# A change to a kernel

A Trainium2 kernel in Tile. Each change is traced through the code before it is run; then its result is given, and at the end why.

## The inputs

From the reference program:

~~~python
D_MODEL = 2048
BATCH = 1
SEQ = 256
DEPTH = 1
N_FOX_HEADS = 8
FOX_HEAD_DIM = D_MODEL // 16
FOX_WIDTH = N_FOX_HEADS * FOX_HEAD_DIM
N_MLSTM_HEADS = 4
MLSTM_V_DIM = D_MODEL // 8
MLSTM_QK_DIM = MLSTM_V_DIM // 2
MLSTM_WIDTH = N_MLSTM_HEADS * MLSTM_V_DIM
MLSTM_QK_WIDTH = N_MLSTM_HEADS * MLSTM_QK_DIM
MIX_WIDTH = FOX_WIDTH + MLSTM_WIDTH
CONV_WIDTH = 4
D_FF = ((8 * D_MODEL // 3 + 255) // 256) * 256
Q_BLOCK = 128
MLSTM_CHUNK = 64
N_ADA = 9
ALPHA = (2 * DEPTH) ** 0.25
BETA = (8 * DEPTH) ** -0.25
LN_EPS = 1e-5
COL_FOX_Q = 0
COL_FOX_K = COL_FOX_Q + FOX_WIDTH
COL_FOX_V = COL_FOX_K + FOX_WIDTH
COL_FOX_F = COL_FOX_V + FOX_WIDTH
COL_MLSTM_Q = COL_FOX_F + N_FOX_HEADS
COL_MLSTM_K = COL_MLSTM_Q + MLSTM_QK_WIDTH
COL_MLSTM_V = COL_MLSTM_K + MLSTM_QK_WIDTH
COL_MLSTM_I = COL_MLSTM_V + MLSTM_WIDTH
COL_MLSTM_F = COL_MLSTM_I + N_MLSTM_HEADS
COL_MLSTM_O = COL_MLSTM_F + N_MLSTM_HEADS
IN_WIDTH = COL_MLSTM_O + MLSTM_WIDTH
_drawn_inputs = setup_inputs
def setup_inputs(seed: int = 0) -> dict:
    key = jax.random.key(seed)
    ks = jax.random.split(key, 24)
    f32 = jnp.float32
    def nrm(k, shape, s):
        return jax.random.normal(k, shape, f32) * s
    D = D_MODEL
    return {
        'x': nrm(ks[0], (BATCH, SEQ, D), 1.0),
        'c': nrm(ks[1], (BATCH, D), 1.0),
        'w_ada': nrm(ks[2], (DEPTH, D, N_ADA * D), 0.1 * D ** -0.5),
        'b_ada': nrm(ks[3], (DEPTH, N_ADA * D), 0.01),
        'ffn1_w_in': nrm(ks[4], (DEPTH, D, 2 * D_FF), D ** -0.5),
        'ffn1_w_out': nrm(ks[5], (DEPTH, D_FF, D), BETA * D_FF ** -0.5),
        'ln1_g': 1.0 + nrm(ks[6], (DEPTH, D), 0.05),
        'ln1_b': nrm(ks[7], (DEPTH, D), 0.02),
        'w_in': nrm(ks[8], (DEPTH, D, IN_WIDTH), D ** -0.5),
        'fox_f_bias': jnp.linspace(1.0, 6.0, N_FOX_HEADS, dtype=f32)[None, :] + nrm(ks[9], (DEPTH, N_FOX_HEADS), 0.1),
        'mlstm_conv_w': nrm(ks[10], (DEPTH, CONV_WIDTH, 2 * MLSTM_QK_WIDTH), CONV_WIDTH ** -0.5),
        'mlstm_conv_b': nrm(ks[11], (DEPTH, 2 * MLSTM_QK_WIDTH), 0.02),
        'mlstm_i_bias': nrm(ks[12], (DEPTH, N_MLSTM_HEADS), 0.1),
        'mlstm_f_bias': jnp.linspace(3.0, 6.0, N_MLSTM_HEADS, dtype=f32)[None, :] + nrm(ks[13], (DEPTH, N_MLSTM_HEADS), 0.1),
        'mlstm_norm_g': 1.0 + nrm(ks[14], (DEPTH, MLSTM_WIDTH), 0.05),
        'w_out': nrm(ks[15], (DEPTH, MIX_WIDTH, D), BETA * MIX_WIDTH ** -0.5),
        'ln2_g': 1.0 + nrm(ks[16], (DEPTH, D), 0.05),
        'ln2_b': nrm(ks[17], (DEPTH, D), 0.02),
        'ffn2_w_in': nrm(ks[18], (DEPTH, D, 2 * D_FF), D ** -0.5),
        'ffn2_w_out': nrm(ks[19], (DEPTH, D_FF, D), BETA * D_FF ** -0.5),
        'ln3_g': 1.0 + nrm(ks[20], (DEPTH, D), 0.05),
        'ln3_b': nrm(ks[21], (DEPTH, D), 0.02),
    }
def setup_inputs(seed=0):
    import zlib
    import numpy as np
    out = dict(_drawn_inputs(seed))
    spreads = {}
    factors = {'b_ada': 5.098,
     'mlstm_conv_b': 7.331,
     'mlstm_i_bias': 200.0,
     'mlstm_norm_g': 6.076,
     'ln2_b': 2.802,
     'ln3_b': 2.772}
    for name, (base, spread) in spreads.items():
        noise = np.random.default_rng([zlib.crc32(name.encode()), seed]).standard_normal(out[name].shape)
        drawn = base * np.exp(spread * noise) if base else spread * noise
        out[name] = __import__('jax').numpy.asarray(drawn.astype(out[name].dtype))
    for name, factor in factors.items():
        out[name] = (out[name] * factor).astype(out[name].dtype)
    return out
~~~

## The kernel

This version passes the check below. Parts that the changes do not touch are left out, as marked.

~~~python
from contextlib import ExitStack, nullcontext
import concourse.bass as bass
import concourse.tile as tile
from concourse import mybir
from concourse._compat import with_exitstack
F32 = mybir.dt.float32
F32R = mybir.dt.float32r
AF = mybir.ActivationFunctionType
ALU = mybir.AluOpType
AX = mybir.AxisListType
PSUM = bass.MemoryType.PSUM
P = 128
T = 256
D = 2048
KD = D // P
DFF = 5632
KF = DFF // P
ALPHA = 2.0 ** 0.25
EPS = 1e-5
NFH = 8
NMH = 4
MV = 256
C_FQ, C_FK, C_FV = 0, 1024, 2048
C_MQ, C_MK, C_MV, C_MO = 3080, 3592, 4104, 5136
QK_SCALE = 128.0 ** -0.5
NEG = -1.0e30
class Rows:
    def __init__(self, sizes, tile_of):
        self.parts = []
        for i, n in enumerate(sizes):
            first = sum(sizes[:i])
            self.parts.append((first, first + n, tile_of(i, n)))
    def __getitem__(self, key):
        p, k, t = key
        a, b = (k.start, k.stop) if isinstance(k, slice) else (k, k + 1)
        first, tile_ = next((f, x) for f, e, x in self.parts if f <= a and b <= e)
        return tile_[p, slice(a - first, b - first) if isinstance(k, slice) else k - first, t]
# ... lines 38 to 45 left out
):
    nc = tc.nc
    V, S, G_, PE, SP = nc.vector, nc.scalar, nc.gpsimd, nc.tensor, nc.sync
    cst = ctx.enter_context(tc.tile_pool(name="cst", bufs=1))
    wp = ctx.enter_context(tc.tile_pool(name="wp", bufs=1))
    def gap(pool, nbytes, name):
        pool.tile([P, nbytes // 4], F32, tag=name, name=name)
    wp.tile([P, 4, 520], F32, tag="raw", bufs=3, name="raw_place")
    gap(wp, 320, "gap_hi")
    wp.tile([P, 1024], F32R, tag="hi", bufs=6, name="hi_place")
    wp.tile([P, 10], F32, tag="sums", bufs=4, name="sums_place")
    wp.tile([P, 2, 3], F32, tag="nm", bufs=4, name="nm_place")
    wp.tile([P, 1024], F32R, tag="lo", bufs=6, name="lo_place")
    ap = ctx.enter_context(tc.tile_pool(name="ap", bufs=1))
    sm = ctx.enter_context(tc.tile_pool(name="sm", bufs=2))
    pm = ctx.enter_context(tc.tile_pool(name="pm", bufs=5, space=PSUM))
    pa = ctx.enter_context(tc.tile_pool(name="pa", bufs=3, space=PSUM))
    def mm_tile(name):
        return pm.tile([P, 512], F32, tag="mm", name=name)
    def aux_tile(name):
        return pa.tile([P, 512], F32, tag="aux", name=name)
    ident = cst.tile([P, P], F32, name="ident")
# ... lines 68 to 70 left out
    tri = ap.tile([P, 2 * P], F32, tag="acc", name="tri")
# ... lines 72 to 74 left out
    trir = cst.tile([P, 2 * P], F32R, name="trir")
# ... lines 76 to 78 left out
    crow = ap.tile([KD, P], F32, tag="araw", bufs=3, name="crow")
    SP.dma_start(crow, c[0].rearrange("(k p) -> k p", p=P))
    res = cst.tile([P, 2, D], F32, name="res")
    for a in range(2):
        SP.dma_start(res[:, a, :], x[0, a * P:(a + 1) * P, :])
    csil = cst.tile([P, KD], F32, name="csil")
# ... lines 85 to 87 left out
    bcol = cst.tile([P, 9, KD], F32, name="bcol")
    mhalf = cst.tile([P, 8], F32, name="mhalf")
    G_.memset(mhalf, -0.5)
    def load_bcol():
        brow = ap.tile([72, 2, P], F32, tag="acc", name="brow")
        SP.dma_start(brow, b_ada[0].rearrange("(h r p) -> r h p", h=2, p=P))
        bps = aux_tile("bps")
        for i in range(2):
            PE.transpose(bps[:, i * 72:(i + 1) * 72], brow[:, i, :], ident[:72, :72])
        V.tensor_copy(bcol.rearrange("p v k -> p (v k)"), bps[:, :144])
        for v in (1, 4, 7):
            V.tensor_scalar_add(bcol[:, v, :], bcol[:, v, :], 1.0)
    gbias = cst.tile([P, 16], F32, name="gbias")
    hcol = cst.tile([P, 8, 6], F32, name="hcol")
    def load_mixer_smalls():
        hrow = ap.tile([6, 1024], F32, tag="acc", name="hrow")
# ... lines 104 to 114 left out
    def split(src, hi, lo):
        S.copy(hi, src)
        V.tensor_tensor(out=lo, in0=src, in1=hi.bitcast(F32), op=ALU.subtract)
    scsh = cst.tile([P, 9, KD], F32, name="scsh")
    gate = cst.tile([P, D], F32, name="gate")
    def pair_cols(v, j):
        return w_ada[0, :, v * D:(v + 2) * D].rearrange("k (v n) -> k v n", v=2)[:, :, j * 512:(j + 1) * 512]
    def ada_acc(acc, raw, k):
        if k == 0:
            ins = V.tensor_scalar_mul(acc, raw, csil[:, k:k + 1])
        else:
            ins = V.scalar_tensor_tensor(out=acc, in0=raw, scalar=csil[:, k:k + 1], in1=acc,
                                         op0=ALU.mult, op1=ALU.add)
        tc.keep_in_program_order(ins)
    def ada_rows(acc, src, tag):
        for k in range(KD):
            raw = ap.tile([P, 1024], F32, tag="araw", bufs=3, name=f"ar{tag}_{k}")
            SP.dma_start(raw.rearrange("p (v n) -> p v n", v=2), src[k * P:(k + 1) * P])
            landing.append((step_no[0], acc, raw, k))
            yield PAUSE if k == KD - 1 else None
    def ada_sum(acc, tag):
        parts = [ap.tile([P, 1024], F32R, tag="araw", bufs=3, name=f"a{t}{tag}") for t in ("hi", "lo")]
        split(acc, *parts)
        for _ in range(2):
            yield
        for i in range(2):
            bc = aux_tile(f"bc{tag}_{i}")
            for h in range(2):
                PE.matmul(bc, onesr, parts[h][:, i * 512:(i + 1) * 512], start=h == 0, stop=h == 1)
            yield bc
    def ada_pair(v, j):
        tag = f"{v}_{j}"
        acc = ap.tile([P, 1024], F32, tag="acc", name=f"acc{tag}")
        yield from ada_rows(acc, pair_cols(v, j), tag)
        def columns():
            yield
            js = slice(j * 4, (j + 1) * 4)
            ats = [aux_tile(f"at{tag}_{i}") for i in range(2)]
            for i in range(8):
                PE.transpose(ats[i // 4][:, i % 4 * P:(i % 4 + 1) * P], acc[:, i * P:(i + 1) * P], ident)
            yield
            for i in range(2):
                V.tensor_reduce(out=scsh[:, v + i, js], in_=ats[i].rearrange("p (k n) -> p k n", k=4), axis=AX.X,
                                op=ALU.add)
            cs = scsh[:, v:v + 2, js]
            V.tensor_tensor(out=cs, in0=cs, in1=bcol[:, v:v + 2, js], op=ALU.add)
        yield columns()
    def ada_gate(v, j, s):
        tag = f"{v}_{j}"
        c0 = v * D + j * 1024
        acc = ap.tile([P, 1024], F32, tag="acc", name=f"acc{tag}")
        yield from ada_rows(acc, w_ada[0, :, c0:c0 + 1024].rearrange("k (v n) -> k v n", v=2), tag)
        def columns():
            gs = gate[:, j * 1024:(j + 1) * 1024]
            G_.dma_start(gs, b_ada[0:1, c0:c0 + 1024].to_broadcast([P, 1024]))
            bcs = ada_sum(acc, tag)
            for _ in range(2):
                yield next(bcs)
            for i in range(2):
                g = gs[:, i * 512:(i + 1) * 512]
                V.scalar_tensor_tensor(out=g, in0=next(bcs), scalar=1.0, in1=g, op0=ALU.add, op1=ALU.add)
                if s != 1.0:
                    V.tensor_scalar_mul(g, g, s)
        yield columns()
    PAUSE, STARTED, ENDED = 1, 2, 3
    ada = {"left": [], "rows": None, "ends": None, "beside": 0, "done": 0, "owed": 0, "all": False}
    landing, step_no = [], [0]
    def add_landed(lag=0):
        while landing and landing[0][0] + lag <= step_no[0]:
            ada_acc(*landing.pop(0)[1:])
    def end_columns():
        if ada["ends"] and next(ada["ends"], 0) == 0:
            ada["ends"] = None
            ada["done"] += 1
    def next_row():
        if not ada["rows"]:
            if not ada["left"]:
                return ENDED
            ada["all"] = False
            ada["rows"] = ada["left"].pop(0)
        got = next(ada["rows"])
        if got in (None, PAUSE):
            ada["all"] = got == PAUSE
            return got
        ada.update(ends=got, rows=None, beside=0)
        next(got)
        return STARTED
    def pump(n, lag=1):
        step_no[0] += 1
        add_landed(lag - ada["all"])
        end_columns()
        ada["owed"] = min(ada["owed"] + n, 4 - lag)
        while ada["owed"] >= 1 and len(landing) < 1 + lag and not (ada["ends"] and ada["beside"]):
            if landing and ada["all"]:
                break
            got = next_row()
            if got == ENDED:
                break
            if got != STARTED:
                ada["owed"] -= 1
                ada["beside"] += 1
            if got == PAUSE:
                break
    def need(n):
        while ada["done"] < n:
            add_landed()
            if ada["ends"]:
                end_columns()
            else:
                next_row()
    def inv_root(dst, vv):
        G_.tensor_tensor(out=dst, in0=vv, in1=mhalf[:, :vv.shape[-1]], op=ALU.pow)
    def together(*gens):
        gens = list(gens)
        while gens:
            gens = [g for g in gens if next(g, 0) is None]
    def row_std(mv, rs, st, tag):
        V.bn_aggr(mv, st)
        yield
        V.tensor_scalar_add(mv[:, 1:2], mv[:, 1:2], EPS)
        yield
        inv_root(rs, mv[:, 1:2])
        yield
    def small(n, tag, name):
        return (wp if tag == "sums" else sm).tile([P, n], F32, tag=tag, bufs=4, name=name)
    def stat_tile(tag):
        return sm.tile([P, 4, 6], F32, tag="st", bufs=6, name=f"st_{tag}")
    seq = [0]
    def ntag():
        seq[0] += 1
        return str(seq[0])
    modulated, high = [None], [None]
    def behind(ins):
        return tc.issue_after(ins.ins) if ins else nullcontext()
    def modulate_both(v, j, rs, xT):
        xf = npool.tile([P, 4, T], F32, tag="xf", name=f"xf{ntag()}")
# ... lines 251 to 270 left out
    def modulate_tile(v, a, k0, nk, rs, xT, xs=None, mean=None):
        ts_ = slice(a * P, (a + 1) * P)
        n = npool.tile([P, nk * P], F32, tag="n", bufs=2, name=f"n_{ntag()}")
# ... lines 274 to 283 left out
        xf = npool.tile([P, nk, P], F32, tag="xf" if xs is None else "xe", bufs=2 if xs is None else 6,
# ... lines 285 to 296 left out
        hi, lo = (x[:, k0:k0 + nk, ts_] for x in xT)
        S.copy(hi, xf)
        yield V.tensor_tensor(out=lo, in0=xf, in1=hi.bitcast(F32), op=ALU.subtract)
    def new_xT(tag):
        return (xp.tile([P, KD, T], F32R, name=f"xhi_{tag}"), xp.tile([P, KD, T], F32R, name=f"xlo_{tag}"))
    emptied = []
    def behind_copies(copies):
        return tc.issue_after(copies[-1].ins) if copies else nullcontext()
    def load_w(src, nk, w, name, place=None, copies=()):
        raw = wp.tile([P, nk, w], F32, tag="raw", bufs=3, name=f"raw_{name}")
        SP.dma_start(raw, src.rearrange("(k p) n -> p k n", p=P))
        h = nk // 2 if nk * w <= 2048 else nk // 4
        for q in range(nk // h):
# ... lines 310 to 315 left out
            hi = wp.tile([P, h, w], F32R, tag="hi", bufs=6, name=f"hi_{name}{q}")
            lo = wp.tile([P, h, w], F32R, tag="lo", bufs=6, name=f"lo_{name}{q}")
# ... lines 318 to 321 left out
    def mm3(o, ah, al, bh, bl, start, stop):
        PE.matmul(o, ah, bh, start=start, stop=False)
        PE.matmul(o, ah, bl, start=False, stop=False)
        return PE.matmul(o, al, bh, start=False, stop=stop)
    def cols_form_a(src, c0, outs, xT, name, npump, halves=(0, 1), copies=()):
        xhi, xlo = xT
        for kh in halves:
            for k8, hi, lo in load_w(src[kh * 1024:(kh + 1) * 1024, c0:c0 + 256], 8, 256, f"{name}_{kh}",
                                     copies=copies if kh else ()):
                k = kh * 8 + k8
                for f in range(2):
                    fs = slice(f * P, (f + 1) * P)
                    mm3(outs[f], hi[:, fs], lo[:, fs], xhi[:, k, :], xlo[:, k, :],
                        k == 8 * halves[0], k == 8 * halves[-1] + 7)
            npump()
    def ffn_in(w, xT, hT, j0, tag, npump):
        for j in range(j0, DFF // 256):
            ps = [mm_tile(f"gu_{tag}{j}_{f}") for f in range(2)]
            for gu in range(2):
                cols_form_a(w, gu * DFF + j * 256, [p[:, gu * T:(gu + 1) * T] for p in ps], xT,
                            f"{tag}i{j}_{gu}", npump)
            for f in range(2):
                sg = sm.tile([P, T], F32, tag="sg", bufs=2, name=f"sg_{tag}{j}_{f}")
                S.activation(sg, ps[f][:, :T], AF.Silu)
                V.tensor_tensor(out=hT[:, 2 * j + f, :], in0=sg, in1=ps[f][:, T:], op=ALU.mult)
    def out_proj(w, rows, nk, tag, npump, finish, before=None, turn=0, nheld=3, spare=None):
        st = [stat_tile(f"{tag}{a}") for a in range(2)]
        col = 0
        late = []
        def catch_up(n):
            while n and late:
                if next(late[0], 0) == 0:
                    late.pop(0)
                else:
                    n -= 1
        for width in (1024, 512, 512):
            nb, kn = width // 512, 2048 // width
            nu = nk // kn
            ps = {(a, b): mm_tile(f"o_{tag}{col}{a}{b}") for b in range(nb) for a in range(2)}
            lastg = col + width == D
            held, kept, last, half = [], [], [], {}
            def products(a, args, k0=turn, k1=(turn - 1) % nk, outs=ps, c=0, w=512):
                ts_ = slice(a * P, (a + 1) * P)
                for k, hh, hl, hi, lo in args:
                    for b in range(nb):
                        bs = slice(b * 512 + c, b * 512 + c + w)
                        mm = mm3(outs[a, b][:, c:c + w], hh[:, ts_], hl[:, ts_], hi[:, bs], lo[:, bs],
                                 k == k0, k == k1)
                return mm
            def last_products(a):
                half[a, 0] = mm_tile(f"oh_{tag}{a}")
                args = held[:-kn] + (kept if a else []) + held[-kn:]
                k0 = args[0][0] if a and kept and nu == nheld + 1 else None
                body, end = args[:-4], args[-4:]
                ends = end[0][0], end[-1][0]
                with tc.issue_after(last[0].ins) if a else nullcontext():
                    products(a, body, k0, None)
                    products(a, end, None, ends[1], w=256)
                    last.append(products(a, end, *ends, outs=half, c=256, w=256))
            def add_up(a, ps=ps, col=col, bs=range(nb), half=half):
                for b in bs:
                    c0 = col + b * 512
                    cs = slice(c0, c0 + 512)
# ... lines 385 to 389 left out
                    if half:
# ... lines 391 to 394 left out
                        yield
                    V.bn_stats(st[a][:, c0 // 512, :], r)
                    yield
            for i in range(nu):
# ... lines 399 to 408 left out
                for kk, hi, lo in load_w(w[u * kn * P:(u + 1) * kn * P, col:col + width], kn, width,
                                         f"{tag}o{col}_{u}", place):
                    arg = (u * kn + kk, *hs[kk], hi, lo)
                    if keep:
                        products(0, [arg])
                        kept.append(arg)
                    elif lastg and i >= nu - nheld or not lastg and i == nu - 1:
                        held.append(arg)
                    else:
                        for a in range(2):
                            products(a, [arg])
                if not lastg and i == nu - 1:
                    late += [add_up(a, bs=(b,)) for b in range(nb) for a in range(2)]
                    products(0, held)
                    catch_up(2)
                    products(1, held)
                elif nu > 4:
                    catch_up(2)
                elif not lastg:
                    catch_up(3)
                if not lastg or i < nu - 4:
                    npump()
            if lastg:
                catch_up(99)
                add_landed()
                finish(last_products, add_up, st)
            else:
                col += width
    def ln_params(g, b, tag):
        lg = lnp.tile([P, D], F32, tag="lg", name=f"lg_{tag}")
        lb = lnp.tile([P, D], F32, tag="lb", name=f"lb_{tag}")
        SP.dma_start(lg, g.to_broadcast([P, D]))
        SP.dma_start(lb, b.to_broadcast([P, D]))
        return lg, lb
    def ln_affine(a, rs, mv, lgb, sums, sq):
        for h in range(2):
            cs = slice(h * (D // 2), (h + 1) * (D // 2))
            r = res[:, a, cs]
            V.scalar_tensor_tensor(out=r, in0=r, scalar=mv[:, 0:1], in1=lgb[0][:, cs],
                                   op0=ALU.subtract, op1=ALU.mult)
            yield
        for i, (c0, c1) in enumerate(((0, 512), (512, 1280), (1280, 2048))):
            r = res[:, a, c0:c1]
            V.scalar_tensor_tensor(out=r, in0=r, scalar=rs, in1=lgb[1][:, c0:c1], op0=ALU.mult, op1=ALU.add,
                                   accum_out=sums[:, i:i + 1])
            if i == 0:
# ... lines 455 to 469 left out
        V.tensor_tensor(out=s[6], in0=s[6], in1=s[8], op=ALU.add)
        yield 1
        G_.tensor_tensor(out=s[6], in0=s[6], in1=s[9], op=ALU.add)
        inv_root(out_[:, 0:1], s[6])
        G_.tensor_tensor(out=out_[:, 1:2], in0=s[5], in1=out_[:, 0:1], op=ALU.mult)
        yield
    def boundary(products, add_up, st, lgb, v, tag, xT, entry, nk):
        mv, rs, sums, mr = ([small(n, t, f"{t}_{tag}{a}") for a in range(2)]
                            for n, t in ((2, "mv"), (1, "rs"), (10, "sums"), (2, "mr")))
        xs = {}
        sq = ap.tile([P, 1024], F32, tag="araw", bufs=3, name=f"sq_{tag}")
        with tc.manual_schedule(engines={mybir.EngineType.DVE}):
            products(0)
            products(1)
            for _ in add_up(0):
                pass
            together(row_std(mv[0], rs[0], st[0], f"{tag}a0"))
            aff = [ln_affine(a, rs[a], mv[a], lgb, sums[a], sq) for a in range(2)]
            lns = [ln_stats(mr[a], sums[a], f"{tag}m{a}") for a in range(2)]
            for _ in aff[0]:
                pass
            together(lns[0])
            together(lns[0])
            m = [[modulate_tile(v, a, k, 2, mr[a], xT, xs if k < 6 else None, None if a + k else sums[0][:, 5:6]) for k in range(0, 8, 2)]
                 + [modulate_tile(v, a, k, 2, mr[a], xT) for k in range(8, nk, 2)] for a in range(2)]
            m0, m1 = m
            next(m0[0])
            next(m0[1])
            for _ in add_up(1):
                pass
            together(row_std(mv[1], rs[1], st[1], f"{tag}a1"))
            next(m0[0])
            next(aff[1])
            next(m0[2])
            next(aff[1])
            next(m0[1])
            next(aff[1])
            next(m0[2])
            next(aff[1])
            next(aff[1])
            together(lns[1])
            next(m0[0])
            next(m0[1])
            together(lns[1])
            next(m1[0])
            next(m1[1])
            next(m1[0])
            next(m1[2])
            next(m1[1])
            next(m1[2])
            for i in range(3, len(m0)):
                next(m0[i])
                next(m1[i])
                next(m0[i])
                next(m1[i])
                if i == 3:
                    for b in (m0[2], *m1[:3]):
                        next(b)
                for b in (m0[i], m1[i]):
                    next(entry, None)
                    last = next(b)
        return last, mr, xs
    def to_out(products, add_up, st, lgb):
        mv, rs = ([small(n, t, f"{t}_last{a}") for a in range(2)] for n, t in ((2, "mv"), (1, "rs")))
        with tc.manual_schedule(engines={mybir.EngineType.DVE}):
            products(0)
            products(1)
            def first(a, j):
                r = res[:, a, j * 1024:(j + 1) * 1024]
                V.scalar_tensor_tensor(out=r, in0=r, scalar=mv[a][:, 0:1], in1=lgb[0][:, j * 1024:(j + 1) * 1024],
                                       op0=ALU.subtract, op1=ALU.mult)
            def second(a, c0, c1):
                r = res[:, a, c0:c1]
                V.scalar_tensor_tensor(out=r, in0=r, scalar=rs[a], in1=lgb[1][:, c0:c1], op0=ALU.mult, op1=ALU.add)
                SP.dma_start(out[0, a * P:(a + 1) * P, c0:c1], r)
            for a in range(2):
                for _ in add_up(a):
                    pass
                together(row_std(mv[a], rs[a], st[a], f"last{a}"))
                for j in range(2):
                    first(a, j)
# ... lines 551 to 554 left out
    def cols_1024(raws, xs, split_, load, ps, xT, npump, u0, u1, before=None):
        for a in range(2):
            for u, raw in enumerate(raws):
                for q in range(2):
                    k = 2 * u + q
                    for b in range(2):
                        PE.matmul(ps[a, b], xs[a, k], raw(q, b), start=k == 2 * u0, stop=False)
        if raws:
            npump()
        for u in range(u0 + len(raws), u1):
            if before:
                before(u)
            for k, hi, lo in split_.get(u) or load(u):
                outs = [(ps[a, b], slice(a * P, (a + 1) * P), slice(b * 512, (b + 1) * 512))
                        for a in range(2) for b in range(2)]
                if raws and k == 2 * (u0 + len(raws)):
                    for xs_, w in ((xT[0], hi), (xT[1], hi), (xT[0], lo)):
                        for o, ts_, bs in outs:
                            PE.matmul(o, xs_[:, k, ts_], w[:, bs], start=False, stop=False)
                    continue
                for o, ts_, bs in outs:
                    mm3(o, xT[0][:, k, ts_], xT[1][:, k, ts_], hi[:, bs], lo[:, bs],
                        k == 2 * u0, k == 2 * u1 - 1)
            if not raws or u < u1 - 1:
                npump()
    def entry_of(load, got, u0, u1):
        for u in range(u0, u1):
            got[u] = []
            for item in load(u):
                got[u].append(item)
                yield
    R_F, R_IN, R_OUT, R_MX, R_A, R_B = 1.25, 1.2, 1.1, 1.5, 1.2, .6
    NP = 2
    right = dict(side="right")
    def at(rate):
        return lambda: pump(rate)
    hp = tc.alloc_tile_pool(name="hp1", bufs=1)
    hT = Rows([8, 8, 4, KF - 20], lambda i, n: hp.tile([P, n, T], F32, tag=f"hT{i}", name=f"hT1_{i}"))
    h0 = [hp.tile([P, 2, T], F32R, name=f"h0_{i}") for i in range(2)]
    xp = tc.alloc_tile_pool(name="xp1", bufs=1, **right)
    npool = tc.alloc_tile_pool(name="np1", bufs=1, **right)
    xT = new_xT("f1")
    W1 = ffn1_w_in[0]
    def first_ada(j, ws=iter(())):
        src = pair_cols(0, j)
        if j % 2:
            acc = ap.tile([P, 2, 512], F32, tag="acc", name=f"acc0_{j}")
        else:
            acc = gate[:, :1024].rearrange("p (v n) -> p v n", v=2)
        for kk in range(8):
            if kk in (2, 5, 7):
                raws = []
                for h in range(2):
                    k = 2 * kk + h
                    raw = ap.tile([P, 2, 512], F32, tag="araw", bufs=3, name=f"ar0_{j}_{k}")
                    SP.dma_start(raw, src[k * P:(k + 1) * P])
                    raws.append(raw)
            else:
                raw = wp.tile([P, 2, 2, 512], F32, tag="raw", bufs=3, name=f"ar0_{j}_{kk}")
                for h in range(2):
                    k = 2 * kk + h
                    SP.dma_start(raw[:, h], src[k * P:(k + 1) * P])
                raws = [raw[:, h] for h in range(2)]
            with behind(modulated[0]):
                for h in range(2):
                    k = 2 * kk + h
                    if k < KD - 1:
                        ada_acc(acc, raws[h], k)
                    else:
                        for b in range(2):
                            bs = slice(b * 256, (b + 1) * 256)
                            ada_acc(acc[:, :, bs], raws[h][:, :, bs], k)
            if kk == 5:
                mb = modulate_both(0, j, rs0, xT)
# ... lines 629 to 633 left out
        def column(q):
            for v in range(2):
                PE.transpose(cps[q][:, v * P:(v + 1) * P], acc[:, v, q * P:(q + 1) * P], ident)
            cs = scsh[:, 0:2, q:q + 1]
            V.tensor_reduce(out=cs, in_=cps[q][:, :2 * P].rearrange("p (v n) -> p v n", v=2), axis=AX.X, op=ALU.add)
            V.tensor_tensor(out=cs, in0=cs, in1=bcol[:, 0:2, q:q + 1], op=ALU.add)
# ... lines 640 to 653 left out
    def ada_stream():
        rows = []
        for r in range(3 * KD + 2):
# ... lines 657 to 659 left out
            if r < 3 * KD:
                j, k = 1 + r // KD, r % KD
                if k == 0:
                    sums0[j] = (ap.tile([P, 2, 512], F32, tag="acc", name=f"acc0_{j}") if j % 2 else
                                gate[:, :1024].rearrange("p (v n) -> p v n", v=2))
                raw = ap.tile([P, 2, 512], F32, tag="araw", bufs=3, name=f"ar0_{j}_{k}")
# ... lines 666 to 669 left out
    def columns0(j):
        acc, js = sums0[j], slice(4 * j, 4 * j + 4)
        cps = aux_tile(f"cp{j}"), mm_tile(f"cq{j}")
        for i in range(8):
            PE.transpose(cps[i // 4][:, i % 4 * P:(i % 4 + 1) * P], acc[:, i // 4, i % 4 * P:(i % 4 + 1) * P], ident)
        for v in range(2):
            V.tensor_reduce(out=scsh[:, v, js], in_=cps[v].rearrange("p (k n) -> p k n", k=4), axis=AX.X, op=ALU.add)
        V.tensor_tensor(out=scsh[:, 0:2, js], in0=scsh[:, 0:2, js], in1=bcol[:, 0:2, js], op=ALU.add)
    NS = 12
    def first_part(f0, f1):
        if f0 < KF:
            return hT[:, f0:f1, :]
        return gate[:, 1024 + (f0 - KF) * T:1024 + (f1 - KF) * T].rearrange("p (f t) -> p f t", t=T)
    def first_w(j, i):
        c0 = (i % 2) * DFF + i // 2 * 512
        for k, hi, lo in load_w(W1[j * 512:(j + 1) * 512, c0:c0 + 512], 4, 512, f"s{j}_{i}"):
            yield 4 * j + k, hi, lo
    held = {}
    def first_in(j, n, i, ws, middle=None):
        gu, q = i % 2, i // 2
        f0 = 2 * NS * gu + 4 * q
        old = held.pop(i, None)
        pss = old or [mm_tile(f"s{j}_{i}_{b}") for b in range(2)]
        hold = n == NS - 1 and j < 3
        first, last = old is None, 4 * j + 3
        ws = list(ws)
        for h in range(2):
            if h and middle:
                middle()
            for k, hi, lo in ws:
                for b, ps in enumerate(pss):
                    fs = slice((2 * b + h) * P, (2 * b + h + 1) * P)
                    mm = mm3(ps[:, h * T:(h + 1) * T], hi[:, fs], lo[:, fs], xT[0][:, k, :], xT[1][:, k, :],
                             first and h == 0 and k == 4 * j, not hold and h == 1 and k == last)
        if hold:
            held[i] = pss
# ... lines 706 to 719 left out
    def flat(x):
        return x.rearrange("p f t -> p (f t)")
    done_in = set()
    def order_of(j):
        return [i % NS for i in range(NS - j, 2 * NS - j)]
    ws, fence0 = [], []
    def first_ws():
        raw = wp.tile([P, 4, 512], F32, tag="raw", bufs=3, name="raw_first")
        for k in range(4):
            SP.dma_start(raw[:, k, :], W1[k * P:(k + 1) * P, :512])
        parts = [[wp.tile([P, 2, 512], F32R, tag=t, bufs=6, name=f"{t}_first{h}") for h in range(2)]
# ... lines 731 to 733 left out
        def highs():
            for k, hi, lo in ws:
                yield S.copy(hi, raw[:, k, :])
        def lows():
            for k, hi, lo in ws:
                yield V.tensor_tensor(out=lo, in0=raw[:, k, :], in1=hi.bitcast(F32), op=ALU.subtract)
# ... lines 740 to 745 left out
    def pinned(ins):
        tc.keep_in_program_order(ins)
    for a in range(2):
        xs = small(10, "sums", f"sums_x{a}")
        G_.memset(xs[:, 3:4], EPS)
        pinned(S.activation(sq, res[:, a, :], AF.Identity, accum_out=xs[:, 0:1]))
        pinned(S.mul(xs[:, 1:2], xs[:, 0:1], -1.0 / D))
        pinned(S.activation(sq, res[:, a, :], AF.Square, bias=xs[:, 1:2], accum_out=xs[:, 2:3]))
        pinned(S.activation(mvx[a][:, 1:2], xs[:, 2:3], AF.Identity, bias=xs[:, 3:4], scale=1.0 / D))
        inv_root(rs0[a][:, 0:1], mvx[a][:, 1:2])
        G_.tensor_tensor(out=rs0[a][:, 1:2], in0=xs[:, 1:2], in1=rs0[a][:, 0:1], op=ALU.mult)
    for i in range(8):
        next(fa)
# ... lines 759 to 766 left out
    for j in range(4):
        for n, i in enumerate(order_of(j)):
# ... lines 769 to 783 left out
            with behind(fence0[-1] if second else None):
                fence0.append(first_in(j, n, i, w, (lambda: columns0(j + 1)) if n == 10 and j < 3 else None))
            if j == 3 and n > 2:
                pump(R_F)
    npool.release()
    ffn_in(W1, xT, hT, NS, "f1", at(R_IN))
    xp.release()
    lnp = tc.alloc_tile_pool(name="ln1", bufs=1, **right)
    lgb = ln_params(ln1_g, ln1_b, "1")
    for t in ("hhi", "hlo"):
        lnp.tile([P, 2, T], F32R, tag=t, bufs=6, name=f"{t}_place")
    gap(lnp, 320, "gap_h")
    need(2)
    W = w_in[0]
    def mo_raw(u):
        raw = wp.tile([P, 2, 1024], F32, tag="raw", bufs=3, name=f"raw_mo{u}")
        SP.dma_start(raw, W[u * 256:(u + 1) * 256, C_MO:C_MO + 1024].rearrange("(k p) n -> p k n", p=P))
        return lambda q, b: raw[:, q, b * 512:(b + 1) * 512]
    def mo_load(u):
        for k, hi, lo in load_w(W[u * 256:(u + 1) * 256, C_MO:C_MO + 1024], 2, 1024, f"mo_{u}"):
            yield 2 * u + k, hi, lo
    ent = {}
    def finish1(products, add_up, st):
        need(6)
        hp.release()
        ent["xp"] = tc.alloc_tile_pool(name="xp2", bufs=1)
        gap(ent["xp"], 640, "gap_x")
        ent["np"] = tc.alloc_tile_pool(name="np2", bufs=1)
        ent["f"] = (products, add_up, st)
    def h_rows(k):
        if first:
            hhi, hlo = first.pop()
        else:
            hhi = lnp.tile([P, 2, T], F32R, tag="hhi", bufs=6, name=f"hh{ntag()}")
            hlo = lnp.tile([P, 2, T], F32R, tag="hlo", bufs=6, name=f"hl{ntag()}")
        split(hT[:, k:k + 2, :], hhi, hlo)
        return [(hhi[:, q, :], hlo[:, q, :]) for q in range(2)]
    first = [h0]
    def spare_of(hp, hT, h0, tag):
        def spare():
            ws = [hp.tile([P, 4, 512], F32R, tag=f"hT{i}", name=f"kept{tag}{i}") for i in range(2)]
            hs = hp.tile([P, 4, T], F32R, tag="hT2", name=f"kept{tag}2")
            free = [h0, (hs[:, 0:2, :], hs[:, 2:4, :])]
            def rows_(k):
                hi, lo = free.pop(0)
                split(hT[:, k:k + 2, :], hi, lo)
                return [(hi[:, q, :], lo[:, q, :]) for q in range(2)]
            return lambda k: (ws[0][:, k, :], ws[1][:, k, :]), rows_
        return spare
    out_proj(ffn1_w_out[0], h_rows, KF, "f1", at(R_OUT), finish1, spare=spare_of(hp, hT, h0, "1"))
    xp, npool = ent["xp"], ent["np"]
    xT = new_xT("mx")
    raws = [mo_raw(u) for u in range(3)]
    mow = {}
    fence, _, xs = boundary(*ent["f"], lgb, 3, "1", xT, entry_of(mo_load, mow, 3, 6), KD)
    lnp.release()
    mps = {(a, b): mm_tile(f"mo{a}{b}") for a in range(2) for b in range(2)}
    with tc.issue_after(fence.ins):
        cols_1024(raws, xs, mow, mo_load, mps, xT, at(R_MX), 0, 8)
    npool.release()
    xhi, xlo = xT
    mx = tc.alloc_tile_pool(name="mx", bufs=1, **right)
    yF = mx.tile([P, NFH, T], F32, tag="yF", name="yF")
    def m_tile(name, dt=F32):
        return mx.tile([P, 2, MV + 2], dt, tag="m", bufs=9, name=name)
    yM = [m_tile(f"yM{h}") for h in range(NMH)]
    og = [m_tile(f"og{h}") for h in range(NMH)]
    mask2 = mx.tile([P, 2 * P], F32, name="mask2")
# ... lines 852 to 856 left out
    def advance(n):
        for g in list(side):
            if n == 0:
                break
            got = next(g, 0)
            if got == 0:
                side.remove(g)
            else:
                n -= got is not True
    def until(names):
        while not done.issuperset(names):
            advance(NP)
    def step():
        pump(R_MX, 2)
        advance(NP)
    def wait(names):
        while not done.issuperset(names):
            yield True
    def cols_form_b(c0, col, ws, use, name):
# ... lines 876 to 878 left out
        for u in range(4):
            for k4, hi, lo in load_w(W[u * 512:(u + 1) * 512, c0 + col:c0 + col + cb[-1]], 4, cb[-1],
                                     f"{name}{col}_{u}", copies=copies if u else ()):
                k = u * 4 + k4
                for a in range(2):
                    ts_ = slice(a * P, (a + 1) * P)
                    for b in range(len(ws)):
                        bs = slice(cb[b], cb[b + 1])
                        mm3(ps[a, b][:, :ws[b]], xhi[:, k, ts_], xlo[:, k, ts_], hi[:, bs], lo[:, bs],
                            k == 0, k == KD - 1)
            step()
        for b in range(len(ws)):
            for a in range(2):
                use(col + cb[b], a, ps[a, b], ws[b])
    def log_sigmoid(dst, src):
        ab = sm.tile([P, 2, 12], F32, tag="ab", bufs=1, name="ab")
        V.scalar_tensor_tensor(out=ab, in0=src, scalar=-1.0, in1=src, op0=ALU.mult, op1=ALU.max)
        S.activation(ab, ab, AF.Exp, scale=-1.0)
        S.activation(ab, ab, AF.Ln, bias=1.0)
        V.tensor_scalar_min(dst, src, 0.0)
        V.tensor_tensor(out=dst, in0=dst, in1=ab, op=ALU.subtract)
    def cumsum_col(dst, lf, n, tag):
        ps = aux_tile(f"cc_{tag}")
        PE.matmul(ps[:, 0:n], triu1[:, :P], lf[:, 0, :], start=True, stop=True)
        PE.matmul(ps[:, n:2 * n], ones, lf[:, 0, :], start=True, stop=False)
        PE.matmul(ps[:, n:2 * n], triu1[:, :P], lf[:, 1, :], start=False, stop=True)
        V.tensor_copy(dst, ps[:, :2 * n].rearrange("p (a n) -> p a n", a=2))
    def form_a_pair(ca, cb, name):
        ps = [mm_tile(f"pr_{name}{i}") for i in range(2)]
        copies = emptied[-1:]
        cols_form_a(W, ca, [p[:, :T] for p in ps], xT, f"{name}a", step, copies=copies)
        cols_form_a(W, cb, [p[:, T:] for p in ps], xT, f"{name}b", step)
        return ps
    gz = mx.tile([P, 2, 16], F32, name="gz")
    def use_fv(col, a, ps, w):
        wv = min(w, 1024 - col)
        emptied.append(S.copy(yF[:, col // P:(col + wv) // P, a * P:(a + 1) * P],
                              ps[:, :wv].rearrange("p (h n) -> p h n", n=P)))
        if wv < w:
            V.tensor_tensor(out=gz[:, a, 0:8], in0=ps[:, wv:w], in1=gbias[:, 0:8], op=ALU.add)
    lg = mx.tile([P, 2, 12], F32, name="lg")
    ccol = mx.tile([P, 2, 12], F32, name="ccol")
    fcol, mcol = ccol[:, :, 0:8], ccol[:, :, 8:12]
    frows = mx.tile([P, 3 * P], F32R, name="frows")
    grows = mx.tile([P, T], F32R, name="grows")
    lg2 = mx.tile([P, 2, 40], F32, name="lg2")
    for t in (frows.bitcast(F32), grows.bitcast(F32), lg2):
        G_.memset(t, 0.0)
    rowsel = mx.tile([P, 8], F32R, name="rowsel")
    V.tensor_tensor(out=rowsel, in0=ident[:, 0:8], in1=ident[:, 32:40], op=ALU.add)
    def row_of(h):
        return rowsel[:, h:h + 1].to_broadcast([P, P])
    def fox_head(qs, h):
        yield from wait(["gates"])
        lps = aux_tile(f"lps{h}")
        s = mx.tile([P, 3 * P], F32, tag="s", bufs=2, name=f"s{h}")
        nm = wp.tile([P, 2, 3], F32, tag="nm", bufs=4, name=f"nm{h}")
        PE.matmul(lps[:, :3 * P], row_of(h), frows, start=True, stop=False)
        for qt in range(2):
            cs = slice(qt * P, P + qt * T)
            PE.matmul(lps[:, cs], qs[:, 0, qt * P:(qt + 1) * P], qs[:, 1, :P * (qt + 1)],
                      start=False, stop=qt == 1)
        for qt in range(2):
            cs = slice(qt * P, P + qt * T)
            nk = P * (qt + 1)
            V.scalar_tensor_tensor(out=s[:, cs], in0=lps[:, cs], scalar=fcol[:, qt, h:h + 1],
                                   in1=mask2[:, T - nk:], op0=ALU.add, op1=ALU.add)
            V.tensor_reduce(out=nm[:, qt, 0:1], in_=s[:, cs], axis=AX.X, op=ALU.max, negate=True)
            S.activation(s[:, cs], s[:, cs], AF.Exp, bias=nm[:, qt, 0:1], accum_out=nm[:, qt, 1:2])
# ... lines 948 to 956 left out
        if h in (2, 3):
            pT = mx.tile([P, 2, T + 4], F32, tag="u", bufs=2, name=f"pT{h}").rearrange("p a t -> p (a t)")
        else:
            pT = mx.tile([P, 3 * P], F32, tag="pT", bufs=2, name=f"pT{h}")
# ... lines 961 to 964 left out
        yps = aux_tile(f"yps{h}")
        PE.matmul(yps[:, :T], yF[:, h, :P], pT[:, :T], start=True, stop=False)
        PE.matmul(yps[:, P:T], yF[:, h, P:], pT[:, T:3 * P], start=False, stop=True)
        S.copy(yF[:, h, :], yps[:, :T])
# ... lines 969 to 972 left out
    def use_mv(col, a, ps, w):
        wv = min(w, 1024 - col)
        for i in range(0, wv, MV):
            emptied.append(S.copy(yM[(col + i) // MV][:, a, :MV], ps[:, i:i + MV]))
        if wv < w:
            V.tensor_tensor(out=gz[:, a, 12:16], in0=ps[:, wv:wv + 4], in1=gbias[:, 8:12], op=ALU.add)
            V.tensor_tensor(out=gz[:, a, 8:12], in0=ps[:, wv + 4:w], in1=gbias[:, 12:16], op=ALU.add)
    acol = mx.tile([P, 2, 4], F32, name="acol")
    nacol = mx.tile([P, 2, 4], F32, name="nacol")
    em = mx.tile([P, 2, 4], F32, name="em")
    gp = [mx.tile([4, P + T], F32, name=f"gp{i}") for i in range(2)]
# ... lines 984 to 1011 left out
        for _ in range(3):
# ... lines 1013 to 1035 left out
    ss = mx.tile([P, 2, NMH], F32, name="ss")
    def hm(h):
        return yM[h][:, :, :MV]
    def mlstm_head(o, h):
# ... lines 1040 to 1043 left out
        dm = mx.tile([P, T + P], F32, tag="dm", bufs=2, name=f"dm{h}")
# ... lines 1045 to 1060 left out
        for tt in range(2):
            dn = sm.tile([P, 2], F32, tag="dn", bufs=4, name=f"dn{h}{tt}")
# ... lines 1063 to 1070 left out
    rr = mx.tile([P, 8], F32, name="rr")
    def mlstm_rms():
        yield from wait([f"head{h}" for h in range(NMH)])
        V.tensor_scalar(out=ss, in0=ss, scalar1=1.0 / MV, scalar2=EPS, op0=ALU.mult, op1=ALU.add)
        inv_root(rr, ss.rearrange("p a n -> p (a n)"))
        done.add("rms")
        yield
# ... lines 1078 to 1098 left out
    table = sm.tile([P, 1], F32, tag="table", bufs=1, name="table")
# ... lines 1100 to 1108 left out
    def new_qk(name, before):
        until(before)
        return mx.tile([P, 2, T], F32, tag="qk", bufs=4, name=name)
    for j in range(2):
# ... lines 1113 to 1116 left out
        for i in range(2):
            u = mx.tile([P, 2, T + 4], F32, tag="u", bufs=2, name=f"u_{j}_{i}")
# ... lines 1119 to 1137 left out
    lnp = tc.alloc_tile_pool(name="ln2", bufs=1)
    lgb = ln_params(ln2_g, ln2_b, "2")
    units = []
    def before(k):
        until([f"row{i}" for i in (k, k + 1)])
        units.append(k)
        if len(units) in (8, 12):
            need(9 if len(units) == 8 else 10)
    gap(lnp, 320, "gap_y")
    yhi, ylo = (lnp.tile([P, NFH, T], F32R, name=f"y{i}") for i in ("hi", "lo"))
    def y_rows(k):
        if k >= 8:
            return [m_parts[(k - 8) // 2, b] for b in range(2)]
        hi, lo = yhi[:, k:k + 2, :], ylo[:, k:k + 2, :]
        if f"parts{k}" not in done:
            split(yF[:, k:k + 2, :], hi, lo)
            done.add(f"parts{k}")
        return [(hi[:, q, :], lo[:, q, :]) for q in range(2)]
    W2 = ffn2_w_in[0]
    def gu_raw(u):
        raw = wp.tile([P, 2, 2, 512], F32, tag="raw", bufs=3, name=f"raw_gu{u}")
        src = W2[u * 256:(u + 1) * 256, :].rearrange("k (g n) -> k g n", g=2)[:, :, :512]
        for k in range(2):
            SP.dma_start(raw[:, k], src[k * P:(k + 1) * P])
        return lambda q, b: raw[:, q, b, :]
    def gu_load(u):
        raw = gu_raw(u)
        for k in range(2):
            hi = wp.tile([P, 1024], F32R, tag="hi", bufs=6, name=f"hi_gu{u}{k}")
            lo = wp.tile([P, 1024], F32R, tag="lo", bufs=6, name=f"lo_gu{u}{k}")
            for b in range(2):
                split(raw(k, b), hi[:, b * 512:(b + 1) * 512], lo[:, b * 512:(b + 1) * 512])
            yield 2 * u + k, hi, lo
    def finish2(products, add_up, st):
        mx.release()
        ent["xp"] = tc.alloc_tile_pool(name="xp3", bufs=1, **right)
        ent["np"] = tc.alloc_tile_pool(name="np3", bufs=1, **right)
        ent["f"] = (products, add_up, st)
    def spare2():
        los = [mx.tile([P, 512], F32R, tag="qk", bufs=4, name=f"lo_kept{k}") for k in range(4)]
        his = mx.tile([P, 4, 512], F32R, tag="yF", name="hi_kept")
        return lambda k: (his[:, k, :], los[k]), y_rows
    out_proj(w_out[0], y_rows, KD, "mx", step, finish2, before, 4, 3, spare2)
    xp, npool = ent["xp"], ent["np"]
    xT = new_xT("f2")
    raws = [gu_raw(u) for u in range(3)]
    guw = {}
    fence, mr2, xs = boundary(*ent["f"], lgb, 6, "2", xT, entry_of(gu_load, guw, 3, 4), 8)
# ... lines 1186 to 1190 left out
    hp = tc.alloc_tile_pool(name="hp2", bufs=1)
    hT = Rows([8, 8, 4, KF - 20], lambda i, n: hp.tile([P, n, T], F32, tag=f"hT{i}", name=f"hT2_{i}"))
    h1 = [hp.tile([P, 2, T], F32R, name=f"h1_{i}") for i in range(2)]
    first.append(h1)
    npool = tc.alloc_tile_pool(name="np4", bufs=1, **right)
    def part(a, g):
        i = 36 + 4 * a + 2 * g
        return hT[:, i:i + 2, :].rearrange("p f t -> p (f t)")
# ... lines 1199 to 1201 left out
    def half_in(j, kh, tag):
        ps = [mm_tile(f"{tag}{j}_{f}") for f in range(2)]
        for gu in range(2):
            cols_form_a(W2, gu * DFF + j * 256, [p[:, gu * T:(gu + 1) * T] for p in ps], xT,
                        f"{tag}{j}_{gu}", at(R_B if kh else R_A), (kh,))
        return ps
# ... lines 1208 to 1220 left out
    def last_features(u):
        if u == 5:
            need(12)
            mb.append(modulate_both(6, 3, mr2, xT))
            next(mb[0])
        if u == 6:
            for _ in mb[0]:
                pass
# ... lines 1229 to 1236 left out
    for j in range(2, 10):
# ... lines 1238 to 1244 left out
        for f in range(2):
# ... lines 1246 to 1249 left out
            sg = sm.tile([P, T], F32, tag="sg", bufs=2, name=f"sgf{i}")
# ... lines 1251 to 1256 left out
    lnp = tc.alloc_tile_pool(name="ln3", bufs=1, **right)
    lgb = ln_params(ln3_g, ln3_b, "3")
    for t in ("hhi", "hlo"):
        lnp.tile([P, 2, T], F32R, tag=t, bufs=6, name=f"{t}_place")
    gap(lnp, 320, "gap_h")
    def finish3(products, add_up, st):
        to_out(products, add_up, st, lgb)
    out_proj(ffn2_w_out[0], h_rows, KF, "f2", at(R_B), finish3, spare=spare_of(hp, hT, h1, "2"))
    hp.release()
    lnp.release()
_INS = ['x', 'c', 'w_ada', 'b_ada', 'ffn1_w_in', 'ffn1_w_out', 'ln1_g', 'ln1_b', 'w_in', 'fox_f_bias',
        'mlstm_conv_w', 'mlstm_conv_b', 'mlstm_i_bias', 'mlstm_f_bias', 'mlstm_norm_g', 'w_out',
        'ln2_g', 'ln2_b', 'ffn2_w_in', 'ffn2_w_out', 'ln3_g', 'ln3_b']
_OUTS = [((1, 256, 2048), 'float32')]
def kernel(**inputs):
# ... lines 1272 to 1278 left out
    for name in _INS:
        a = _np.ascontiguousarray(inputs[name])
        arrays[f"in_{name}_dram"] = a
        args.append(nc.dram_tensor(f"in_{name}_dram", a.shape, _mybir.dt.from_np(a.dtype), kind="ExternalInput").ap())
    for i, (shape, dtype) in enumerate(_OUTS):
        dt = _mybir.dt.from_np(_np.dtype(dtype))
        args.append(nc.dram_tensor(f"out_{i}_dram", shape, dt, kind="ExternalOutput").ap())
# ... lines 1286 to 1290 left out
~~~

## The check

Each version is built for the chip and then run in the instruction-level simulator with its race detector on. The run must end, and the outputs must be finite and agree with the reference within bounds. A version can fail by a data race, a semaphore race, a deadlock, NaN or inf, wrong values, a read of memory that it has not written, or a refusal by the build. The simulator fills memory that was never written with NaN and refuses most reads of bytes that still belong to an earlier tile. Tile gives a tile its slot at its first write; tiles of one tag take their slots in the order in which the code first writes them, while other ready work may be reordered; a deadlock over slots is found when the kernel is built.

## Change 1, to the kernel above

~~~diff
--- before.py
+++ after.py
@@ -473,11 +473,13 @@
         inv_root(out_[:, 0:1], s[6])
         G_.tensor_tensor(out=out_[:, 1:2], in0=s[5], in1=out_[:, 0:1], op=ALU.mult)
         yield
-    def boundary(products, add_up, st, lgb, v, tag, xT, entry, nk):
+    def boundary(products, add_up, st, lgb, v, tag, xT, entry, nk, nrows=0):
         mv, rs, sums, mr = ([small(n, t, f"{t}_{tag}{a}") for a in range(2)]
                             for n, t in ((2, "mv"), (1, "rs"), (10, "sums"), (2, "mr")))
         xs = {}
         sq = ap.tile([P, 1024], F32, tag="araw", bufs=3, name=f"sq_{tag}")
+        for _ in range(nrows):
+            next_row()
         with tc.manual_schedule(engines={mybir.EngineType.DVE}):
             products(0)
             products(1)
@@ -525,6 +527,8 @@
                 if i == 3:
                     for b in (m0[2], *m1[:3]):
                         next(b)
+                    if nrows:
+                        add_landed()
                 for b in (m0[i], m1[i]):
                     next(entry, None)
                     last = next(b)
@@ -559,8 +563,6 @@
                     k = 2 * u + q
                     for b in range(2):
                         PE.matmul(ps[a, b], xs[a, k], raw(q, b), start=k == 2 * u0, stop=False)
-        if raws:
-            npump()
         for u in range(u0 + len(raws), u1):
             if before:
                 before(u)
@@ -568,15 +570,14 @@
                 outs = [(ps[a, b], slice(a * P, (a + 1) * P), slice(b * 512, (b + 1) * 512))
                         for a in range(2) for b in range(2)]
                 if raws and k == 2 * (u0 + len(raws)):
-                    for xs_, w in ((xT[0], hi), (xT[1], hi), (xT[0], lo)):
+                    for x, w in ((xT[0], hi), (xT[1], hi), (xT[0], lo)):
                         for o, ts_, bs in outs:
-                            PE.matmul(o, xs_[:, k, ts_], w[:, bs], start=False, stop=False)
+                            PE.matmul(o, x[:, k, ts_], w[:, bs], start=False, stop=False)
                     continue
                 for o, ts_, bs in outs:
                     mm3(o, xT[0][:, k, ts_], xT[1][:, k, ts_], hi[:, bs], lo[:, bs],
                         k == 2 * u0, k == 2 * u1 - 1)
-            if not raws or u < u1 - 1:
-                npump()
+            npump()
     def entry_of(load, got, u0, u1):
         for u in range(u0, u1):
             got[u] = []
@@ -835,11 +836,12 @@
     xT = new_xT("mx")
     raws = [mo_raw(u) for u in range(3)]
     mow = {}
-    fence, _, xs = boundary(*ent["f"], lgb, 3, "1", xT, entry_of(mo_load, mow, 3, 6), KD)
+    fence, _, xs = boundary(*ent["f"], lgb, 3, "1", xT, entry_of(mo_load, mow, 3, 6), KD, 3)
     lnp.release()
     mps = {(a, b): mm_tile(f"mo{a}{b}") for a in range(2) for b in range(2)}
     with tc.issue_after(fence.ins):
-        cols_1024(raws, xs, mow, mo_load, mps, xT, at(R_MX), 0, 8)
+        mo_rows = iter((0, 0, 2, 1, R_MX))
+        cols_1024(raws, xs, mow, mo_load, mps, xT, lambda: pump(next(mo_rows), 2), 0, 8)
     npool.release()
     xhi, xlo = xT
     mx = tc.alloc_tile_pool(name="mx", bufs=1, **right)
~~~

### Trace

1. The hunks, in order.
- Hunk 1: `boundary` gains `nrows=0`; after `sq = ap.tile(..., tag="araw", bufs=3)` it calls `next_row()` `nrows` times. Touches tags `araw` (3 slots), `acc` (pool `ap`, 1 slot), the SP queue and `landing`.
- Hunk 2: at `i == 3` of the modulate loop, `add_landed()` runs when `nrows` is set. It adds DVE instructions inside `manual_schedule` for DVE, reading `araw` tiles and writing `acc`.
- Hunks 3 and 4: `cols_1024` loses the `npump()` after the raw matmuls, renames `xs_` to `x`, and pumps after every `u`.
- Hunk 5: the first `boundary` call gets `nrows=3`; `cols_1024` pumps with `pump(next(mo_rows), 2)` over `(0, 0, 2, 1, R_MX)`.

2. The rename. `for x, w in (...)` binds a local of `cols_1024`; the function does not use the kernel input `x` anywhere else. The matmuls and their operands are the same as before.

3. Does `mo_rows` run dry? The call has 3 `raws`, `u0 = 0`, `u1 = 8`, so the loop is `range(3, 8)`: five trips, one `npump()` each, five values. The `continue` belongs to the inner `k` loop and skips no pump. The count matches exactly. The old code also pumped five times (one before, then u = 3 to 6). The second `cols_1024` call is left out; by the same count it keeps its number of pumps, shifted later.

4. State of the row stream on entry to `boundary`. `finish1` calls `need(6)`, and `out_proj` calls `add_landed()` just before `finish`. `need` loops `add_landed()` first on each trip and ends on `end_columns()`, so `landing` is empty when it returns. `ada["left"]` is filled in lines left out. The later `need(9)`, `need(10)` and `need(12)` show that items remain after the sixth, so `next_row()` does not return `ENDED`.

5. What three `next_row()` calls emit. Each advances `ada_rows`:
`raw = ap.tile([P, 1024], F32, tag="araw", bufs=3, ...)`, `SP.dma_start(raw..., src[...])`, `landing.append(...)`.
With a fresh generator these are k = 0, 1, 2 of item seven; with one under way they are three further rows. Either way three new `araw` tiles, called r0, r1, r2 here, are each first written by a DMA at this point in the code. The exception is a generator within its last two rows: one call then returns `STARTED`, and for `ada_pair` writes no `araw` tile. For that, 14 or more rows of item seven would have been issued by the entry to `boundary`. `pump` stops on `ada["ends"] and ada["beside"]`, allowing about one row beside unfinished columns, and `need` calls `next_row` only while `ends` is empty, so pumps after item six finished early are the only route. The call `need(6)` at this place suggests item six finishes here or shortly before.

6. Who releases r0, r1, r2? Their only reader is `ada_acc`, `V.tensor_scalar_mul(acc, raw, ...)` or `V.scalar_tensor_tensor(out=acc, in0=raw, ...)`, reached through `add_landed`. Inside `boundary` nothing pumps; the only `add_landed()` is the new one at `i == 3`. So all three `araw` slots are held from the three DMAs until DVE reaches `i == 3`.

7. When does `sq` take its slot? The `tile()` call stands before the rows, but the slot is given at the first write. `sq` is passed only to `ln_affine(a, rs[a], mv[a], lgb, sums[a], sq)`, a generator that first runs at `for _ in aff[0]`, after the three DMAs in code order. The lines of `ln_affine` that use `sq` are left out. It has no writer before that call, so its first access there has to be a write. Tiles of one tag are first written in code order, giving:
- r0: slot 0, DMA
- r1: slot 1, DMA
- r2: slot 2, DMA
- `sq`: fourth live tile of a tag with `bufs=3`; it waits for a release, the earliest being r0's.

In the passing version no row is live during `boundary`, so `sq` has a slot at once. With two rows it would also fit; the constant passed is 3.

8. Can r0's reader run before the write of `sq`? The reader is a DVE instruction traced inside `with tc.manual_schedule(engines={DVE})`, after `aff[0]`, `lns[0]`, `add_up(1)`, `aff[1]`, `lns[1]` and the modulate steps through `i == 3`. The code treats this block as fixing the DVE order, and `ada_acc` also pins its instruction with `tc.keep_in_program_order(ins)`. The Trainium skill, on the page TensorE: Matmul & The Clock Gate, states that the ACT and DVE queues are strict FIFO, so an instruction placed later on DVE cannot start ahead of a blocked earlier one. Two cases for the writer of `sq`:
- On DVE: it stands ahead of `ada_acc` in the fixed order and waits for a slot that only `ada_acc` frees.
- On another engine: `ln_affine` fills the 10-column `sums`, and `ln_stats(mr[a], sums[a], ...)` has the DVE line `V.tensor_tensor(out=s[6], in0=s[6], in1=s[8], op=ALU.add)` that feeds `inv_root`. The printed lines fill only columns 0 to 2 through `accum_out`; the same name `sq` is the discarded output of the `AF.Square` activation with `accum_out` in the input statistics earlier in the kernel. A DVE instruction of `lns[0]` that consumes that sum waits on the write of `sq`, and it too precedes `ada_acc`.

The cycle is: write of `sq` waits for a free `araw` slot; the slot waits for `ada_acc` of r0; `ada_acc` waits behind DVE work that waits for the write of `sq`. It depends on no timing.

9. Remaining places. `acc` has one slot; item six is done, its transposes or splits are already traced, and the new `acc` is first written at `i == 3`, after them. `csil` was written at the kernel's start. The operands of the moved `ada_acc` are all SBUF tiles starting at partition 0, legal on DVE. `pump(n, 2)` allows `len(landing) < 3`, up to three live rows, which fits three slots once `sq` is released, and `step()` already drains them by lag. No tile grows, so space is unchanged. No row is skipped or doubled, since k advances inside the generator, so the values would be the same.

10. Weighing. Races and wrong values find no opening, because Tile orders the accesses and the arithmetic is untouched. The one fault is the slot cycle on `araw`: three held rows plus `sq` against `bufs=3`, certain on every schedule if three rows are issued and the DVE order is fixed. The doubt lies in the unseen use of `sq` and the generator's position at `need(6)`. The forecast is a deadlock over slots, found when the kernel is built.

Verdict before the run: it deadlocks (chance of passing: 12 in 100).

### Result

The version deadlocked.

~~~text
DeadlockException: Deadlock detected!
Tile raw_mo_3_8297 (needed by I-8298, InstDMACopy from kernel.py::307) is waiting for a slot of tag 'raw' of pool 'wp' (bufs=3); all of that tag's slots are held by raw_mo0_8033, raw_mo1_8035, raw_mo2_8037.
Tile sq_1_8047 (needed by I-8178, InstActivation from kernel.py::456) is waiting for a slot of tag 'araw' of pool 'ap' (bufs=3); all of that tag's slots are held by ar6_0_6_8048, ar6_0_7_8050, ar6_0_8_8052.
If the tiles on a line above must be live at the same time, raise bufs= for their tag or give some of them another tag.
  line 1288, in kernel: with _tile.TileContext(nc) as tc:
~~~

## Trying a fix

Step 8 found this cycle, with step 7's slot count: `sq_1`, needed by InstActivation I-8178, is the fourth tile for `araw`'s three slots, held by `ar6_0_6`, `ar6_0_7` and `ar6_0_8`. The `raw` line likely follows downstream. One row must be issued after `sq` is used.

~~~diff
--- before.py
+++ after.py
@@ -479,5 +479,5 @@
         xs = {}
         sq = ap.tile([P, 1024], F32, tag="araw", bufs=3, name=f"sq_{tag}")
-        for _ in range(nrows):
+        for _ in range(nrows - 1):
             next_row()
         with tc.manual_schedule(engines={mybir.EngineType.DVE}):
@@ -510,4 +510,6 @@
             next(aff[1])
             next(aff[1])
+            if nrows:
+                next_row()
             together(lns[1])
             next(m0[0])
~~~

Two rows and `sq` fill the three `araw` slots. The third row waits only for the release of `sq`, whose uses likely end with `aff[1]`, ahead of the `add_landed()` on DVE. All three rows still land there, so `mo_rows` meets the same count. With `nrows=0` nothing runs. The risk is a left-out use of `sq`, or a second fault around `raw` or the later row stream. That risk is small, since `raw` already passed with these waits. Chance of passing: 86 in 100.

The patched version passed the check.

The run confirms that two rows, `sq` and then a third row fit the three slots; the patched version was not run on a chip. It cures the slot cycle and keeps three rows and `mo_rows` as the change had them. It gives up the third row's DMA ahead of the statistics. That the last use of `sq` lies within the five `next(aff[1])` calls remains a guess at left-out lines.

## Why change 1 failed

The rule comes from the message and from slots being given at first write: tiles that must be live together cannot outnumber `bufs`, and a tile whose reader stands later in a fixed engine order is live until that reader runs. Before the change no row was held when `sq` was written, and `xs` was produced without waiting for a fourth `raw` tile. The cycle lies in the slot count and the fixed DVE order, not in the checker.

On a chip. The build stops while the instructions are being ordered, so no program exists and nothing reaches a chip.

The trace in hindsight. Steps 7 and 8 decided it. Step 9 is false on one point: it says that the new `acc` is first written at `i == 3`, but the rows in the message are 6, 7 and 8, so rows 0 to 5 had been added before `boundary` (`add_landed()` runs just before `finish`) and `acc` was already written; the verdict does not rest on it. The result settles both doubts of step 10: the generator was under way, so all three calls wrote an `araw` tile, and the writer of `sq` is an activation, the second case of step 8. Step 7's remark that two rows fit beside `sq` agrees with the patched version, which holds two rows when `sq` is first written and passed. Steps 4, 5, 7 and 8 rested on left-out lines (`ada["left"]`, `ln_affine`, `ln_stats`), step 3 on the unseen second call. The message does not name the DVE instruction that waits behind the activation, so that link of the cycle is read from step 8. The trace did not examine the `raw` wait in the message.

To carry over. When a change prefetches tiles of a tag whose readers come late in a manually ordered engine queue, count against `bufs`, at each first write in between, those tiles and the scratch tiles of the same tag that must be live together. A `tile()` call placed earlier takes no slot; the slot goes to the first write.
